# A change to a kernel

A Trainium2 kernel in raw Bass. Each change is traced through the code before it is run; then its result is given, and at the end why.

## The inputs

From the reference program:

~~~python
D_MODEL = 1024
BATCH = 1
SEQ = 512
DEPTH = 1
N_ATTN_HEADS = 8
HEAD_DIM = 64
ATTN_WIDTH = N_ATTN_HEADS * HEAD_DIM
POOL_WIDTH = D_MODEL - ATTN_WIDTH
POOL_WINDOWS = (2, 4, 8, 16)
N_POOL_GROUPS = len(POOL_WINDOWS)
POOL_GROUP = POOL_WIDTH // N_POOL_GROUPS
IN_WIDTH = 3 * ATTN_WIDTH + POOL_WIDTH
MOBA_BLOCK = 256
MOBA_TOPK = 3
QUERY_CHUNK = 32
D_FF = 4 * D_MODEL
EPS = 1e-6
N_MEM = 256
R_HEAD = 64
R_HEADS = D_MODEL // R_HEAD
R_WIDTH = R_HEADS * R_HEAD
R_LORA_W = 64
R_LORA_A = 64
R_LORA_G = 160
LNX_EPS = 64e-5
N_HEADS = 16
N_KV = 4
N_HG = N_HEADS // N_KV
CMP_BLOCK = 32
CMP_STRIDE = 16
CMP_HIDDEN = 256
SEL_BLOCK = 64
SEL_TOPK = 16
WINDOW = 512
Q_BLOCK = 32
FORCE_SCORE = 1e4
REL_BUCKETS = 32
REL_MAX_DIST = 128
CA_HEADS = 4
CA_HEAD_DIM = D_MODEL // CA_HEADS
D_FF_2 = 2816
CONV_W = 3
NORM_EPS = 1e-6
QK_EPS = 1e-6
RWKV_COLS = 3 * R_WIDTH + R_LORA_W + R_LORA_A + R_LORA_G
NSA_KV = N_KV * HEAD_DIM
GATE_COLS = 2 * D_MODEL
_drawn_inputs = setup_inputs
def setup_inputs(seed=0):
    out = dict(first_inputs(seed))
    for name, value in second_inputs(seed + 1).items():
        if name != "x":
            out[name + "_2"] = value
    return out
def setup_inputs(seed=0):
    import zlib
    import numpy as np
    out = dict(_drawn_inputs(seed))
    spreads = {}
    factors = {'norm_mix': 3.377,
     'pool_scale': 4.211,
     'norm_mlp': 2.721,
     'rel_bias_2': 195.312,
     'norm_mix_2': 4.297,
     'rwkv_w2_2': 4.836,
     'rwkv_a0_2': 4.141,
     'rwkv_kk_2': 44.296,
     'rwkv_ka_2': 5.61,
     'rwkv_lnx_w_2': 64.0,
     'rwkv_lnx_b_2': 64.0,
     'nsa_q_gain_2': 26.073,
     'nsa_k_gain_2': 26.021,
     'cmp_pe_k_2': 8.0,
     'cmp_pe_v_2': 26.664,
     'norm_cross_2': 8.0,
     'norm_mem_2': 8.0,
     'ca_q_gain_2': 8.0,
     'ca_k_gain_2': 8.0,
     'norm_ffn_2': 28.702,
     'ffn_conv_b_2': 38.498}
    for name, (base, spread) in spreads.items():
        noise = np.random.default_rng([zlib.crc32(name.encode()), seed]).standard_normal(out[name].shape)
        drawn = base * np.exp(spread * noise) if base else spread * noise
        out[name] = __import__('jax').numpy.asarray(drawn.astype(out[name].dtype))
    for name, factor in factors.items():
        out[name] = (out[name] * factor).astype(out[name].dtype)
    return out
~~~

## The kernel

This version passes the check below. Parts that the changes do not touch are left out, as marked.

~~~python
from contextlib import ExitStack
import concourse.bass as bass
import numpy as np
from concourse import mybir
F32 = mybir.dt.float32
F32R = mybir.dt.float32r
ACT = mybir.ActivationFunctionType
ALU = mybir.AluOpType
AX = mybir.AxisListType
P = 128
S = 512
D = 1024
DT_ = D // P
NT = S // P
HD = 64
# ... lines 16 to 21 left out
NKV = 4
HQ = 16
# ... lines 24 to 31 left out
RING = 4
SPLIT = 2
NA, NX = 3, 5
UNIT = 1024
# ... lines 36 to 69 left out
    at = 0
# ... lines 71 to 81 left out
VECS = {}
def vec_columns():
    at = 0
# ... lines 85 to 92 left out
class Core:
    def __init__(self, nc, ctx):
        self.nc, self.ctx = nc, ctx
        self.units = []
# ... lines 97 to 102 left out
    def sb(self, name, shape):
        return self.ctx.enter_context(self.nc.sbuf_tensor(name, shape, F32))
    def sem(self, name):
        return self.ctx.enter_context(self.nc.semaphore(name))
    def take_acc(self, n=1):
        a = self.n_acc
        self.n_acc += n
        return a
    def take_aux(self, n=1):
        a = self.n_aux
        self.n_aux += n
        return a
    def take_unit(self, acc, n=UNIT):
        self.units.append((len(self.units), n, acc, None))
        return len(self.units) - 1
    def take_split(self, acc, n=UNIT, last=True):
        self.units.append((len(self.units), n, acc, len(self.split)))
        self.n_used += 0 if last else 1
        self.split.append((len(self.units) - 1, acc, last, self.n_used))
        return len(self.split) - 1
    def bind_split(self, m, acc):
        g, _, last, used = self.split[m]
        self.split[m] = (g, acc, last, used)
        self.units[g] = (g, self.units[g][1], acc, m)
    def reserve(self, name, n):
        a = self.count.get(name, 0)
        self.count[name] = a + n
        return a
    def set_up(self):
        sem = self.sem
        self.acc_full = sem("acc_full")
        self.acc_drained = [sem(f"acc_drained{b}") for b in range(NA)]
        self.aux_full = sem("aux_full")
        self.aux_drained = [sem(f"aux_drained{b}") for b in range(NX)]
        self.w_loaded = [sem(f"w_loaded{i}") for i in range(RING)]
        self.w_hi_ready = sem("w_hi_ready")
        self.w_lo_ready = sem("w_lo_ready")
        self.split_used = sem("split_used")
# ... lines 141 to 146 left out
        self.xn_ready = sem("xn_ready")
# ... lines 148 to 167 left out
    def acc(self, t):
        return self.ps[:, t % NA, :]
    def aux(self, t):
        return self.ps[:, NA + t % NX, :]
    def wait_acc_full(self, eng, t):
        eng.wait_ge(self.acc_full, t + 1)
    def wait_acc_drained(self, eng, t):
        eng.wait_ge(self.acc_drained[t % NA], t // NA + 1)
    def open_acc(self, pe, t):
        if t >= NA:
            self.wait_acc_drained(pe, t - NA)
    def wait_aux_full(self, eng, t):
        eng.wait_ge(self.aux_full, t + 1)
    def wait_aux_drained(self, eng, t):
        eng.wait_ge(self.aux_drained[t % NX], t // NX + 1)
    def open_aux(self, pe, t):
        if t >= NX:
            self.wait_aux_drained(pe, t - NX)
# ... lines 186 to 189 left out
        _, acc, last, used = self.split[m]
# ... lines 191 to 207 left out
    def split_product(self, pe, out, units, src, wait=False, m=P):
        at = 0
# ... lines 210 to 225 left out
    def vec(self, name, i=0, lo=0, hi=P):
        c = VECS[name] + i
        return self.vecs[lo:hi, c:c + 1]
    def const(self, name, lo=0, hi=P):
        at, n = CONST[name]
        return self.consts[lo:hi, at:at + n]
# ... lines 232 to 234 left out
    def __init__(self, k):
        self.k = k
        k.stages.append(self)
    def sync(self, sp):
        pass
    def tensor(self, pe):
        pass
    def vector(self, dve):
        pass
    def scalar(self, act):
        pass
# ... lines 246 to 248 left out
    def __init__(self, k, t, n, eps, floor=False):
        self.k, self.t, self.n, self.eps, self.floor = k, t, n, eps, floor
        self.at = k.reserve("root", 1)
# ... lines 252 to 270 left out
class Norm(Stage):
    def __init__(self, k, src, dst, gain, wait_src, n=S, source=None, apart=False):
# ... lines 273 to 276 left out
        self.src, self.dst, self.gain, self.wait_src, self.n = src, dst, gain, wait_src, n
        self.t = None if apart else k.take_acc()
        self.root = InverseRoot(k, self.t, n, EPS)
        self.sq0 = k.reserve("square", DT_)
        self.used0 = k.reserve("used", DT_ - 1)
        self.ready0 = k.reserve("xn", DT_)
    def wait_dst(self, pe, j):
        pe.wait_ge(self.k.xn_ready, self.ready0 + j + 1)
    def move_mean(self):
        self.t = self.root.t = self.k.take_acc()
    def tile_vector(self, dve, j):
        pass
    def tile_scalar(self, act, j):
        k = self.k
        self.wait_src(act, j)
        if j >= 2:
            act.wait_ge(k.square_used, self.used0 + (max(1, j - 2) if self.gradual else j - 1))
        act.activation(k.square[:, j % 2, 0:self.n], self.src[:, j, :], ACT.Square).then_inc(k.square_ready, 1)
    def scalar(self, act):
        for j in range(DT_ - 1 if self.gradual else 0, DT_):
            self.tile_scalar(act, j)
        if not self.apart:
            self.root.guess(act)
    def tensor(self, pe):
        if not self.apart:
            self.mean(pe)
# ... lines 303 to 332 left out
class DeferredNorm(Stage):
    def __init__(self, k, name, x, gain, hi, lo, wait_src, source=None, power=1, squared=None):
        super().__init__(k)
        self.x, self.gain, self.hi, self.lo, self.wait_src, self.gradual = x, gain, hi, lo, wait_src, source is not None
# ... lines 337 to 341 left out
        self.lo_ready = k.sem(f"{name}_lo_ready")
# ... lines 343 to 349 left out
    def tile_scalar(self, act, j):
        self.high(act, j)
        self.square(act, j)
# ... lines 353 to 361 left out
    def tile_vector(self, dve, j):
        self.wait_hi(dve, j)
        dve.scalar_tensor_tensor(self.lo[:, j, :], self.x[:, j, :], self.k.vec(self.gain, j), self.hi[:, j, :].bitcast(F32),
                                 ALU.mult, ALU.subtract).then_inc(self.lo_ready, 1)
# ... lines 366 to 373 left out
    def vector(self, dve):
        for j in range(DT_ - 1 if self.gradual else 0, DT_):
            self.tile_vector(dve, j)
# ... lines 377 to 384 left out
    def mean(self, pe):
# ... lines 386 to 389 left out
        pe.matmul(k.aux(self.t), k.const("ones"), k.square[:, 3, :], start=True, stop=True).then_inc(k.aux_full, 1)
    def take(self, dve):
        k = self.k
        k.wait_aux_full(dve, self.t)
        dve.tensor_scalar(k.root_in[:, :], k.aux(self.t), EPS, None, ALU.add).then_inc(k.aux_drained[self.t % NX], 1)
    def guess(self, act):
# ... lines 396 to 398 left out
        act.activation(k.root_y[:, :], k.root_ln[:, :], ACT.Exp, scale=-0.5).then_inc(k.root_ready, 1)
    def refine(self, dve):
        k = self.k
        y, r, m = k.root_y[:, :], k.root[:, :], k.root_in[:, :]
        dve.wait_ge(k.root_ready, self.root0 + 1)
        k.after_dve(dve, dve.tensor_tensor(r, y, y, ALU.mult))
        k.after_dve(dve, dve.scalar_tensor_tensor(r, r, -0.5, m, ALU.mult, ALU.mult))
# ... lines 406 to 426 stand in the diff
        self.x, self.gain, self.both, self.hi, self.lo, self.wait_src = x, gain, both, hi, lo, wait_src
        self.factor, (self.inner_in, self.inner_y, self.inner) = factor, inner
        source.norm = self
        self.t = [k.take_aux() for _ in range(2)]
        self.hi_ready = k.sem(f"{name}_hi_ready")
        self.lo_ready = k.sem(f"{name}_lo_ready")
# ... lines 433 to 438 left out
    def wait_lo(self, eng, j):
        eng.wait_ge(self.lo_ready, j + 1)
    def tile_scalar(self, act, j):
# ... lines 442 to 445 left out
        act.activation(self.hi[:, j, :], self.x[:, j, :], ACT.Copy, scale=self.both[:, j:j + 1]).then_inc(self.hi_ready, 1)
        for b in range(2):
            if j >= 2:
                act.wait_ge(k.square_used, self.used0 + 2 * (j - 2) + b + 1)
            act.activation(k.square[:, b if j else 2 + b, :], self.x[:, j, :], ACT.Square,
                           scale=k.vec(self.gain, j) if b else 1.0).then_inc(k.square_ready, 1)
    def tile_vector(self, dve, j):
        self.wait_hi(dve, j)
        dve.scalar_tensor_tensor(self.lo[:, j, :], self.x[:, j, :], self.both[:, j:j + 1], self.hi[:, j, :].bitcast(F32),
                                 ALU.mult, ALU.subtract).then_inc(self.lo_ready, 1)
    def scalar(self, act):
        self.tile_scalar(act, DT_ - 1)
        self.k.act_tables(act, LN_EXP)
    def vector(self, dve):
        self.tile_vector(dve, DT_ - 1)
# ... lines 461 to 499 left out
        host.beside = self
        self.src, self.dst, self.gain, self.wait_src, self.n = src, dst, gain, wait_src, n
# ... lines 502 to 505 left out
        self.ready0 = k.reserve("xn", DT_)
    def wait_dst(self, eng, j):
        eng.wait_ge(self.k.xn_ready, self.ready0 + j + 1)
# ... lines 509 to 553 left out
class Project(Stage):
    def __init__(self, k, outs, src, wait_src, drains, groups=(8,), kind="features", m=P, n=S):
        super().__init__(k)
        self.src, self.wait_src, self.drains, self.groups, self.kind, self.m, self.n = (
            src, wait_src, drains, groups, kind, m, n)
        self.outs, self.begin = outs, None
        self.ts, self.us = [], []
        for _ in range(outs):
# ... lines 562 to 564 left out
    def tensor(self, pe):
        k = self.k
        total = sum(self.groups)
        for i, (t, units) in enumerate(zip(self.ts, self.us)):
# ... lines 569 to 590 left out
            mm.then_inc(k.acc_full, 1)
    def run(self, eng, name):
        for i, (t, drain) in enumerate(zip(self.ts, self.drains)):
# ... lines 594 to 597 left out
    def vector(self, dve):
        self.run(dve, "vector")
    def scalar(self, act):
        self.run(act, "scalar")
    def gpsimd(self, pool):
        self.run(pool, "gpsimd")
class SplitTiles(Stage):
    def __init__(self, k, name, src, hi, lo, wait_src, alone=False, lo_free=None, hosted=False):
        super().__init__(k)
        self.alone, self.lo_free, self.hosted = alone, lo_free, hosted
# ... lines 608 to 618 stand in the diff
    def high(self, act, j):
        self.wait_src(act, j)
        act.activation(self.hi[:, j, :], self.src[:, j, :], ACT.Copy).then_inc(self.hi_ready, 1)
# ... lines 622 to 628 stand in the diff
        for j in range(0, self.tiles, 1 if self.alone else 2):
            self.rest(pool, j)
    def vector(self, dve):
        if self.lo_free:
            self.lo_free(dve)
        for j in range(1, self.tiles, 2):
            if not self.alone:
                self.rest(dve, j)
class SplitStage(Stage):
    def __init__(self, k, after):
        super().__init__(k)
        self.ts, self.us = [], []
# ... lines 641 to 647 left out
        self.us.append([self.k.take_split(t, size, last=(i == len(sizes) - 1)) for i, size in enumerate(sizes)])
        return t
    def tensor(self, pe):
        pass
    def convert_first(self, eng, convert):
        if not self.begun:
            for u in self.us[0]:
                convert(eng, u)
    def convert_next(self, eng, convert, i):
        for u in self.us[i + 1] if i + 1 < len(self.us) else self.then.us[0] if self.then else []:
            convert(eng, u)
class Begin(SplitStage):
    def __init__(self, k, host=None, inside=False):
        super().__init__(k, None)
        self.host, self.inside = host, inside
        if host is not None:
            host.begin = self
    def vector(self, dve):
        if not self.inside:
            self.convert_rest(dve)
# ... lines 668 to 671 left out
    def scalar(self, act):
        if self.host is None:
            self.convert(act)
class Ahead(Stage):
    def __init__(self, k):
        super().__init__(k)
        self.us = [k.take_split(None) for _ in range(SPLIT)]
    def scalar(self, act):
        for u in self.us:
            self.k.convert_hi(act, u)
    def vector(self, dve):
        for u in self.us:
            self.k.convert_lo(dve, u)
class SplitProject(SplitStage):
    def __init__(self, k, outs, src, drains, groups=1, wait=True, after=None, deferred=False):
        super().__init__(k, after)
        self.src, self.drains, self.wait, self.norm, self.deferred = src, drains, wait, None, deferred
        self.beside = None
        for _ in range(outs):
# ... lines 691 to 700 left out
    def run(self, eng, name, convert):
        self.convert_first(eng, convert)
        for i, t in enumerate(self.ts):
# ... lines 704 to 721 left out
            if name in self.drains[i]:
                self.drains[i][name](eng, t)
# ... lines 724 to 728 left out
            if self.beside is not None:
                if name == "scalar":
                    self.beside.scalar_step(eng, i)
                else:
                    self.beside.vector_step(eng, i)
    def vector(self, dve):
# ... lines 735 to 740 stand in the diff
        act.activation(dst, k.acc(t)[0:m, 0:n], ACT.Copy, scale=scale).then_inc(k.acc_drained[t % NA], 1)
    return {"scalar": scalar}
def copy_tokens(k, dst, m, blocks=NT):
    def scalar(act, t):
        k.wait_acc_full(act, t)
        src = k.acc(t)[:, 0:blocks * m].rearrange("p (b m) -> p b m", m=m)
        act.activation(dst, src, ACT.Copy).then_inc(k.acc_drained[t % NA], 1)
    return {"scalar": scalar}
def scale_out(k, dst, gain):
    def scalar(act, t):
        k.wait_acc_full(act, t)
        act.activation(dst, k.acc(t), ACT.Copy, scale=gain).then_inc(k.acc_drained[t % NA], 1)
    return {"scalar": scalar}
def add_residual(k, x):
    def vector(dve, t):
        k.wait_acc_full(dve, t)
        dve.tensor_tensor(x, x, k.acc(t), ALU.add).then_inc(k.acc_drained[t % NA], 1)
    return {"vector": vector}
def scaled_out(k, dst, scale, root):
    def vector(dve, t):
        k.wait_acc_full(dve, t)
        dve.scalar_tensor_tensor(dst, k.acc(t), scale, root, ALU.mult, ALU.mult).then_inc(k.acc_drained[t % NA], 1)
    return {"vector": vector}
def add_scaled(k, x, root, tmp, dst=None):
    def vector(dve, t):
        k.wait_acc_full(dve, t)
        k.wait_acc_drained(dve, t - 2)
        k.after_dve(dve, dve.tensor_tensor(tmp, k.acc(t), root, ALU.mult))
        dve.tensor_tensor(x if dst is None else dst, x, tmp, ALU.add).then_inc(k.acc_drained[t % NA], 1)
    return {"vector": vector}
class Hidden:
    def __init__(self, k, hi, lo, tmp):
        self.k, self.hi, self.lo, self.tmp = k, hi, lo, tmp
# ... lines 774 to 776 left out
        self.lo_ready = k.sem("mlp_lo_ready")
    def drain(self, n):
        k = self.k
        relu, square = self.tmp[:, n % 2, :], self.tmp[:, 2 + n % 2, :]
        hi, lo = self.hi[n // 8 % 2][:, n % 8, :], self.lo[n // 8 % 2][:, n % 8, :]
# ... lines 782 to 798 left out
    def __init__(self, hidden, g):
        self.hidden, self.first = hidden, 8 * g
        self.hi, self.lo = hidden.hi[g % 2], hidden.lo[g % 2]
        self.drains = [hidden.drain(8 * g + i) for i in range(8)]
# ... lines 803 to 806 left out
class Load(Stage):
    def __init__(self, k, x, consts, vecs, weights):
        super().__init__(k)
        self.x, self.consts, self.vecs, self.w = x, consts, vecs, weights
    def sync(self, sp):
        k = self.k
        sp.dma_start(k.vecs[:, :], self.vecs).then_inc(k.vec_loaded, 16)
        for g, n, _, _ in k.units:
# ... lines 815 to 819 left out
            if g >= RING:
                _, _, acc, split = k.units[g - RING]
# ... lines 822 to 832 left out
        self.ts = [k.take_acc() for _ in range(4)]
# ... lines 834 to 873 left out
    def __init__(self, q, keys, values, table, gate=None, compressed=None, first=True, last=True, ready=()):
        self.q, self.keys, self.values, self.table, self.gate, self.compressed = q, keys, values, table, gate, compressed
        self.first, self.last, self.ready = first, last, ready
TRI = [0, 128, 384, 768]
TRI_N = 1280
# ... lines 879 to 883 left out
        self.units, self.dst, self.b = units, dst, buf
        self.acc0, self.aux0 = k.n_acc, k.n_aux
        sem = lambda s: k.sem(f"{name}_{s}")
# ... lines 887 to 897 left out
        self.pair, self.t_order, self.t_at, self.t_count = [], [], {}, [0, 0]
# ... lines 899 to 950 left out
        ident = self.k.const("ident")
# ... lines 952 to 1013 left out
        b, at = self.b, slice(2 * i, 2 * i + 2)
# ... lines 1015 to 1105 left out
        self.q, self.keys, self.table, self.gates, self.mx, self.wait_q, self.waits = (
            q, keys, table, gates, mx, wait_q, waits)
        self.wait_table = wait_table
        self.ts = [k.take_aux() for _ in range(4)]
        self.shifted = k.sem("compressed_shifted")
        self.p_ready = k.sem("compressed_probs")
        self.done = k.sem("compressed_scaled")
# ... lines 1113 to 1115 left out
        for half in range(2):
# ... lines 1117 to 1156 left out
    def scalar(self, act):
        act.wait_ge(self.shifted, 1)
        x = row(self.table)
        act.activation(x, x, ACT.Exp).then_inc(self.p_ready, 1)
class ProjectNorm(Stage):
    def __init__(self, k, outs, src, wait_src, raw, dst, gain, mean, span=1, n=S, eps=EPS, beside=None):
        super().__init__(k)
        self.outs, self.src, self.wait_src, self.raw, self.dst, self.gain, self.mean, self.span, self.n = (
            outs, src, wait_src, raw, dst, gain, mean, span, n)
        self.ts, self.us, self.mt, self.roots, self.beside = [], [], [], [], beside
# ... lines 1167 to 1178 left out
        self.ready0 = k.reserve("xn", outs)
    def wait_dst(self, eng, i):
        eng.wait_ge(self.k.xn_ready, self.ready0 + i + 1)
# ... lines 1182 to 1230 left out
        for a, root in enumerate(self.roots):
# ... lines 1232 to 1242 left out
        self.operands, self.line, self.line_dram, self.wide_dram, self.wide, self.comp, self.wait_wide = (
            operands, line, line_dram, wide_dram, wide, comp, wait_wide)
        self.ts = [k.take_acc() for _ in range(2)]
# ... lines 1246 to 1253 left out
        for half, t in enumerate(self.ts):
# ... lines 1255 to 1260 left out
        for half, t in enumerate(self.ts):
# ... lines 1262 to 1287 left out
    def __init__(self, k, outs, src, raw, dst, gain, mean, span=1, after=None, ahead=None, beside=None, filler=None):
        super().__init__(k, after)
        self.outs, self.src, self.raw, self.dst, self.gain, self.mean, self.span = outs, src, raw, dst, gain, mean, span
        self.mt, self.roots, self.ahead, self.beside = [], [], len(ahead.us) if ahead else 0, beside
# ... lines 1292 to 1307 left out
        self.ready0 = k.reserve("xn", outs)
    def wait_dst(self, eng, i):
        eng.wait_ge(self.k.xn_ready, self.ready0 + i + 1)
# ... lines 1311 to 1382 left out
        self.ready = k.sem("table_operands_ready")
# ... lines 1384 to 1403 left out
class Blocks(Stage):
    def __init__(self, k, host, src, raw_ready, staged, closed):
        super().__init__(k)
        host.beside = self
        self.src, self.raw_ready, self.staged, self.closed = src, raw_ready, staged, closed
# ... lines 1409 to 1412 left out
    def place(self, dve, b):
        k = self.k
        self.raw_ready(dve, b)
        first = VECS[("pe_k", "pe_v")[b]]
# ... lines 1417 to 1436 left out
    def vector(self, dve):
        self.place(dve, 1)
class Compress(Stage):
# ... lines 1440 to 1525 left out
    def scalar_step(self, act, i):
# ... lines 1527 to 1531 left out
        if i == 1:
# ... lines 1533 to 1538 left out
            for e in range(2):
                row = slice(32 * e, 32 * e + NCMP)
                ins = act.activation(self.values[row], k.aux(self.vt)[row, 0:256].rearrange("p (g d) -> p g d", d=HD), ACT.Copy)
            ins.then_inc(k.aux_drained[self.vt % NX], 1)
        if i == 3:
# ... lines 1544 to 1546 left out
            act.activation(y, y, ACT.Exp, scale=-0.5).then_inc(self.scalar_done, 1)
    def vector_step(self, dve, i):
        k = self.k
        m, y, r = (self.key_norm[:, n, :] for n in (1, 2, 3))
        if i == 3:
            k.wait_aux_full(dve, self.mt)
            dve.tensor_scalar(m, k.aux(self.mt)[:, 0:124], EPS, None, ALU.add).then_inc(k.aux_drained[self.mt % NX], 1)
        if i == 4:
# ... lines 1555 to 1557 left out
            k.after_dve(dve, dve.scalar_tensor_tensor(r, r, 1.5, y, ALU.add, ALU.mult))
            dve.scalar_tensor_tensor(self.keys, self.keys_raw, k.vec("k_gain", 0), r, ALU.mult, ALU.mult).then_inc(
                self.vector_done, 1)
    def wait_done(self, eng):
# ... lines 1562 to 1581 stand in the diff
        self.g, self.wait = g, wait
    def vector(self, dve):
        self.wait(dve)
        self.k.after_dve(dve, dve.tensor_scalar(row(self.g), row(self.g), 0.5, 0.5, ALU.mult, ALU.add))
class DirectTiles(SplitTiles):
    def __init__(self, k, name, src, hi, lo, wait_src, hosted=False):
        super().__init__(k, name, src, hi, lo, wait_src, alone=True, hosted=hosted)
    def gpsimd(self, pool):
        pass
    def vector(self, dve):
        for j in range(0 if self.hosted else self.tiles):
            self.rest(dve, j)
class Gated(SplitStage):
    FIRST, EACH = 1, 2
    def __init__(self, k, y, xn, merged, tanh, wait_merged, after=None):
        super().__init__(k, after)
        self.y, self.xn, self.merged, self.tanh, self.wait_merged = y, xn, merged, tanh, wait_merged
        for _ in range(2 * DT_):
            self.take()
        self.gt, self.bt = self.ts[0:DT_], self.ts[DT_:]
    def tensor(self, pe):
        k = self.k
        for i, t in enumerate(self.ts):
            k.open_acc(pe, t)
            k.split_product(pe, k.acc(t), self.us[i], self.xn if i < DT_ else self.y, wait=(i % DT_ == 0))
    def hosted(self, i):
        at = self.EACH * (i - self.FIRST)
# ... lines 1609 to 1635 left out
class RwkvInputs(SplitStage):
    def __init__(self, k, xn, rkv, zwa, zg, aa, bb, end, lora, tmp, stream, normed, after=None):
# ... lines 1638 to 1714 left out
    def tensor(self, pe):
        k = self.k
        pick, spread = self.tmp["pick"], self.tmp["spread"]
# ... lines 1718 to 2298 left out
    def __init__(self, k, host, name, src, hi, lo, wait_src, first=2):
        super().__init__(k, name, src, hi, lo, wait_src, alone=True)
        host.hosted, self.first = self, first
    def scalar(self, act):
        pass
# ... lines 2304 to 2309 left out
    def __init__(self, k, src, dst):
        self.k, self.src, self.dst = k, src, dst
        self.ts, self.us = [], []
# ... lines 2313 to 2329 left out
    def wait(self, eng, i):
        self.k.wait_acc_drained(eng, self.ts[i])
# ... lines 2332 to 2525 left out
    def __init__(self, k, name, dst, src, waits):
        super().__init__(k)
        self.dst, self.src, self.waits = dst, src, waits
        self.done = k.sem(name)
# ... lines 2530 to 2533 left out
    def wait_done(self, eng):
        eng.wait_ge(self.done, 16)
class Alibi(Stage):
    def __init__(self, k, table):
        super().__init__(k)
        self.table = table
        self.ready = k.sem("alibi_ready")
    def scalar(self, act):
        k = self.k
        act.wait_ge(k.const_loaded, 16)
        for h in range(H1):
            act.activation(self.table[:, h, :], k.const("neg_dist"), ACT.Copy,
                           scale=float(2.0 ** (-8.0 * (h + 1) / H1))).then_inc(self.ready, 1)
class Store(Stage):
    def __init__(self, k, out, wait_x):
        super().__init__(k)
        self.out, self.wait_x = out, wait_x
        self.stored = k.sem("out_stored")
# ... lines 2552 to 2556 left out
class Buffers:
    def __init__(self, view, slots, ct, small):
        slots = [view(at, [TRI_N]) for at in slots]
        self.p, self.pt = (slots[0:2], slots[2:4]), slots[4:6]
        self.ct = view(ct, [S], parts=64)
        self.negmax, self.sum, self.inv = (view(small + 16 * i, [2, 2 * NT]) for i in range(3))
class CrossBuffers:
    def __init__(self, view, at):
        self.p = view(at, [2, NT * N_MEM])
        self.pt = view(at + 2048, [2 * S])
        self.max, self.negmax, self.sum, self.inv = (view(at + 3072 + 8 * i, [2, NT]) for i in range(4))
def build(nc, x, consts, vecs, weights, bucket, rel, rel_last, mem, lora_in, out):
    with ExitStack() as ctx:
# ... lines 2570 to 2573 left out
        k.w_hi = ctx.enter_context(nc.sbuf_tensor("w_hi", [P, SPLIT, UNIT], F32R))
        k.w_lo = ctx.enter_context(nc.sbuf_tensor("w_lo", [P, SPLIT, UNIT], F32R))
# ... lines 2576 to 2583 left out
        with nc.sbuf_tensor("arena", [P, ARENA], F32) as arena:
# ... lines 2585 to 2590 left out
        def view_r(name, at, shape):
            assert at + int(np.prod(shape)) <= ARENA, (at, shape)
            with ExitStack() as place:
                if at:
                    place.enter_context(nc.sbuf_tensor(f"below_{name}", [P, at], F32))
# ... lines 2596 to 2607 left out
        xn = view(4096, [DT_, S])
# ... lines 2609 to 2611 left out
        def tiles(ap):
            return lambda j: ap[:, j, :]
# ... lines 2614 to 2617 left out
        v1 = view(16384, [NT, S])
        u1 = view(18432, [4, 16 + S])
        sums = view(20544, [2, 16 + S])
        mixed = view(21600, [4, S])
# ... lines 2622 to 2645 stand in the diff
                                  lambda j, e, p=p: v1[:, j, p * P + e * HD:p * P + (e + 1) * HD],
                                  lambda e, p=p: alibi[:, 2 * p + e, :], ready=ready))
        begin_out = Begin(k)
# ... lines 2649 to 2665 left out
        for g in range(1, 5):
            last = down[-1] if down else up[-1]
            if g < 4:
                last = SplitProject(k, 8, xs, hidden[g].drains, wait=False, after=last)
# ... lines 2670 to 2713 left out
        xs6 = SplitTiles(k, "gate_input", xn, view_r("gate_input_hi", 0, [DT_, S]),
                         view_r("gate_input_lo", 24576, [DT_, S]),
                         lambda e, j: (scan.wait_end(e), load_xn.wait_done(e)), alone=True, hosted=True)
# ... lines 2717 to 2721 left out
        ys = SplitTiles(k, "rwkv_y", rr, view_r("rwkv_y_hi", 12288, [DT_, S]), view_r("rwkv_y_lo", 30272, [DT_, S]),
                        lambda e, c: br.wait_out(e, c), alone=True, hosted=True)
        br = RwkvGated(k, scan, zg, inp.zg_ready, rr, vv, view(30272, [DT_, S]), kk, xs6, ys, merged, table_rows, begin_gated)
        wide = view(8192, [HQ, S])
        q2 = view(16384, [DT_, S])
        kd = [view(24576 + 2048 * i, [NKV, S]) for i in range(2)]
        vs = [view(28672 + 1024 * i, [NT, 256]) for i in range(2)]
        comp = view(30720, [HQ, NT * NCMP])
        comp_line = view(30720, [HQ * NT * NCMP + 1])
        gate = view(32704, [NT, 48])
        kraw = [view(32896 + 1024 * i, [2, S]) for i in range(2)]
        kc, vc = view(28672, [2, S]), view(29696, [2, S])
        staged = (view(32896, [16, 124]), row(k.square)[:, 0:16 * 124].rearrange("p (a b) -> p a b", b=124))
        chid, keys_raw, key_norm = view(37224, [2, 249]), view(37724, [124]), view(38232, [4, 124])
        craw, ctmp = view(32896, [2, 256], parts=124), view(33408, [2, 256], parts=124)
        keys, values = view(37848, [124]), view(37972, [NKV, HD], parts=64)
        buf2 = Buffers(view, [0, TRI_N, 2 * TRI_N] + [32896 + TRI_N * i for i in range(3)], 36736, 3840)
        tb = BiasTables(k, table_rows, view(36200, [1024], parts=HQ), line_dram, wide_dram, wide, comp,
                        lambda e: k.wait_acc_full(e, br.ts[-1]))
        pkv = SplitProject(k, 4, xs6, [copy_out(k, (kc, vc)[i // 2][:, i % 2, :]) for i in range(4)], wait=False, after=br)
        ahead = Ahead(k)
        blocks = Blocks(k, pkv, (kc, vc), lambda e, b: k.wait_acc_drained(e, pkv.ts[2 * b + 1]), staged,
                        chid[:, 1, 248:249])
        def gate_tanh():
            def scalar(act, t):
                k.wait_acc_full(act, t)
                act.activation(gate, k.acc(t)[:, 0:NT * 48].rearrange("p (b m) -> p b m", m=48), ACT.Tanh,
                               scale=0.5).then_inc(k.acc_drained[t % NA], 1)
# ... lines 2750 to 2754 left out
        nq = SplitProjectNorm(k, DT_ + 4, xs6, lambda i: q2[:, i, :] if i < DT_ else kraw[(i - DT_) // 2][:, i % 2, :],
                              lambda i: q2[:, i, :] if i < DT_ else kraw[(i - DT_) // 2][:, i % 2, :],
                              lambda i: gain8[:, 0:1] if i < DT_ else k.vec("k_gain", 1 + (i - DT_) // 2), "head_mean",
                              ahead=ahead, beside=cmp_)
# ... lines 2759 to 2776 stand in the diff
                                      lambda j, e, b=b, g=g: vs[b][:, j, g * HD:(g + 1) * HD],
                                      lambda e, pair=pair: wide[:, 2 * pair + e, :], gate=gate[:, :, at:at + 4:3],
                                      compressed=(comp_line[:, 2 * pair * NT * NCMP:], values[:, slot, :]) if b == 0 else None,
                                      first=(b == 0), last=(b == 1), ready=ready if b == 0 else ()))
        begin_gated2 = Begin(k)
        at2 = Attention(k, "nsa", pairs, lambda p: q2[:, p, :], buf2)
        load_x = Move(k, "x_back", k.x, x_dram, [save_x.wait_done, lambda e: at2.wait_out(e, DT_ - 1)])
        mem_t = view(32768, [DT_, N_MEM])
        load_mem = Move(k, "mem_loaded", mem_t, mem, [lambda e: at2.wait_out(e, DT_ - 1)])
        xs7 = DirectTiles(k, "gate2_input", xn, view_r("gate2_input_hi", 8192, [DT_, S]),
# ... lines 2787 to 2790 left out
        bn = Gated(k, ys2, xs7, merged, tanh, lambda e: [k.wait_acc_drained(e, t) for t in br.bt], after=begin_gated2)
        ms = SplitTiles(k, "merged", merged, view_r("merged_hi", 16384, [DT_, S]), view_r("merged_lo", 4096, [DT_, S]),
                        lambda e, c: e.wait_ge(k.merged_ready, c + 1))
        def add_half(i):
            def vector(dve, t):
# ... lines 2796 to 2798 left out
                dve.scalar_tensor_tensor(k.x[:, i, :], k.acc(t), 0.5, k.x[:, i, :], ALU.mult, ALU.add).then_inc(
                    k.acc_drained[t % NA], 1)
# ... lines 2801 to 2803 left out
        xn32 = view(8192, [DT_, S])
# ... lines 2805 to 2813 left out
        pq3 = SplitProjectNorm(k, 8, xs8, tiles(q3), tiles(q3), lambda i: k.vec("ca_q_gain", i % 2), "ones256", span=2,
                               after=begin_cross, filler=mv)
# ... lines 2816 to 2828 left out
        def scaled_gain(dve):
            dve.tensor_scalar(gain8[:, :], k.vec("q_gain"), 0.125, None, ALU.mult).then_inc(gain_ready, 1)
            first, second = (k.vecs[:, VECS[n]:VECS[n] + DT_] for n in ("norm_final", "norm_mix_2"))
# ... lines 2832 to 2836 left out
        def _(sp):
# ... lines 2838 to 2840 left out
        def _(pe):
# ... lines 2842 to 2844 left out
        def _(dve):
# ... lines 2846 to 2850 left out
        def _(act):
# ... lines 2852 to 2854 left out
        def _(pool_engine):
# ... lines 2856 to 2858 left out
def tiled(w, m=P):
    kt = w.shape[0] // P
    return [w[:, i:i + m].reshape(kt, P, -1).transpose(1, 0, 2).reshape(P, -1) for i in range(0, w.shape[1], m)]
def cut_units(tile, sizes):
    out, at = [], 0
    for n in sizes:
# ... lines 2865 to 2874 stand in the diff
    units += up[0:8]
    for g in range(1, 5):
        units += up[8 * g:8 * g + 8] + [t[g - 1] for t in down]
    w2 = a["w_in_2"][0]
    mixer = tiled(w2[:, 0:RWKV_COLS])
# ... lines 2880 to 2884 left out
    part = {}
# ... lines 2886 to 2893 left out
    units += tiled(part["kc"]) + tiled(part["vc"]) + queries[0:SPLIT] + tiled(part["g"], 48)
    for s in "kv":
        units += list(a[f"cmp_w1_{s}_2"][0].reshape(4, 4, P, 256).transpose(0, 2, 1, 3).reshape(4, P, 1024))
    ck = a["cmp_w2_k_2"][0].reshape(2, P, HD)
# ... lines 2898 to 2904 stand in the diff
    units += tiled(wkv[:, 0:1024]) + tiled(a["ca_wq_2"][0]) + tiled(wkv[:, 1024:2048]) + tiled(a["ca_wo_2"][0])
    up = a["ffn_up_2"][0]
    for gw, bw in zip(tiled(up[:, 0:D_FF2]), tiled(up[:, D_FF2:])):
# ... lines 2908 to 2953 left out
~~~

## The check

Each version is built for the chip and then run in the instruction-level simulator with its race detector on. The run must end, and the outputs must be finite and agree with the reference within bounds. A version can fail by a data race, a semaphore race, a deadlock, NaN or inf, wrong values, a read of memory that it has not written, or a refusal by the build. The simulator fills memory that was never written with NaN and refuses most reads of bytes that still belong to an earlier tile.

## Change 1, to the kernel above

~~~diff
--- before.py
+++ after.py
@@ -406,21 +406,6 @@
         k.after_dve(dve, dve.scalar_tensor_tensor(r, r, 1.5, y, ALU.add, ALU.mult))
         if self.squared is not None:
             k.after_dve(dve, dve.tensor_tensor(self.squared, r, r, ALU.mult))
-class Normalized(Stage):
-    def __init__(self, k, src, dst, gain, root, beside):
-        super().__init__(k)
-        self.src, self.dst, self.gain, self.root = src, dst, gain, root
-        beside.norm = self
-        self.ready0 = k.reserve("xn", DT_)
-    def wait_dst(self, eng, j):
-        eng.wait_ge(self.k.xn_ready, self.ready0 + j + 1)
-    def tile_scalar(self, act, j):
-        pass
-    def tile_vector(self, dve, j):
-        dve.scalar_tensor_tensor(self.dst[:, j, :], self.src[:, j, :], self.k.vec(self.gain, j), self.root,
-                                 ALU.mult, ALU.mult).then_inc(self.k.xn_ready, 1)
-    def vector(self, dve):
-        self.tile_vector(dve, DT_ - 1)
 class TwinNorm(Stage):
     def __init__(self, k, name, x, gain, both, hi, lo, wait_src, source, factor, inner):
         super().__init__(k)
@@ -608,11 +593,12 @@
         self.src, self.hi, self.lo, self.wait_src = src, hi, lo, wait_src
         self.tiles = src.shape[1]
         self.hi_ready = k.sem(f"{name}_hi_ready")
-        self.lo_ready = [k.sem(f"{name}_lo_even_ready"), k.sem(f"{name}_lo_odd_ready")]
+        self.lo_ready = [k.sem(f"{name}_lo_{part}_ready") for part in (("all",) if alone else ("even", "odd"))]
     def wait_hi(self, eng, j):
         eng.wait_ge(self.hi_ready, j + 1)
     def wait_lo(self, eng, j):
-        eng.wait_ge(self.lo_ready[j % 2], j // 2 + 1)
+        n = len(self.lo_ready)
+        eng.wait_ge(self.lo_ready[j % n], j // n + 1)
     def scalar(self, act):
         for j in range(0 if self.hosted else self.tiles):
             self.high(act, j)
@@ -622,7 +608,7 @@
     def rest(self, eng, j):
         self.wait_hi(eng, j)
         eng.tensor_tensor(self.lo[:, j, :], self.src[:, j, :], self.hi[:, j, :].bitcast(F32), ALU.subtract).then_inc(
-            self.lo_ready[j % 2], 1)
+            self.lo_ready[j % len(self.lo_ready)], 1)
     def gpsimd(self, pool):
         if self.lo_free:
             self.lo_free(pool)
@@ -735,6 +721,101 @@
         self.run(dve, "vector", self.k.convert_lo)
     def scalar(self, act):
         self.run(act, "scalar", self.k.convert_hi)
+class SplitTokens(SplitStage):
+    WIDE, HALF = 256, 4
+    def __init__(self, k, src, drains, after, lo_used=None):
+        super().__init__(k, after)
+        self.src, self.drains = src, drains
+        self.lo_used = k.sem(lo_used) if lo_used else None
+        self.root_tokens = None
+        for _ in drains:
+            pair = [k.take_acc(), k.take_acc()]
+            self.ts.append(pair)
+            self.us += [[k.take_split(pair[1], UNIT, last=(half == 1))] for half in range(2)]
+    def wait_lo_used(self, eng):
+        eng.wait_ge(self.lo_used, 1)
+    def product(self, pe, t, b, c, half, kind):
+        k, src = self.k, self.src
+        at, u = self.HALF * half + c, self.u
+        w = (k.w_lo if kind == "hi lo" else k.w_hi)[:, u % SPLIT, :].rearrange("p (c m) -> p c m", m=self.WIDE)
+        x = src.lo if kind == "lo hi" else src.hi
+        first, last = (("hi hi", "lo hi"), ("lo hi", "hi lo"))[half]
+        return pe.matmul(k.acc(t)[:, (b % 2) * self.WIDE:(b % 2 + 1) * self.WIDE], x[:, at, b * P:(b + 1) * P], w[:, c, :],
+                         start=(half == 0 and b % 2 == 0 and c == 0 and kind == first),
+                         stop=(half == 1 and b % 2 == 1 and c == self.HALF - 1 and kind == last))
+    def tensor(self, pe):
+        k = self.k
+        if self.root_tokens is not None:
+            self.root_tokens.tensor(pe)
+        for i, (unit,) in enumerate(self.us):
+            half, banks = i % 2, self.ts[i // 2]
+            self.u = unit
+            pe.wait_ge(k.w_lo_ready, unit + 1)
+            if half == 0:
+                for n, t in enumerate(banks):
+                    k.open_acc(pe, t)
+                    for b in (2 * n, 2 * n + 1):
+                        for c in range(self.HALF):
+                            for kind in ("hi hi", "hi lo", "lo hi"):
+                                mm = self.product(pe, t, b, c, half, kind)
+                mm.then_inc(k.split_used, 1)
+                continue
+            for b in range(NT):
+                for c in range(self.HALF):
+                    mm = self.product(pe, banks[b // 2], b, c, half, "lo hi")
+            if i == len(self.us) - 1 and self.lo_used is not None:
+                mm.then_inc(self.lo_used, 1)
+            for n, t in enumerate(banks):
+                for b in (2 * n, 2 * n + 1):
+                    for c in range(self.HALF):
+                        for kind in ("hi hi", "hi lo"):
+                            mm = self.product(pe, t, b, c, half, kind)
+                mm.then_inc(k.acc_full, 1)
+    def scalar(self, act):
+        self.convert_first(act, self.k.convert_hi)
+        for i in range(len(self.us)):
+            self.convert_next(act, self.k.convert_hi, i)
+            for n in range(2 if i % 2 else 0):
+                self.drains[i // 2](act, self.ts[i // 2][n], n)
+    def vector(self, dve):
+        if self.root_tokens is not None:
+            self.root_tokens.vector(dve)
+        self.convert_first(dve, self.k.convert_lo)
+        for i in range(len(self.us)):
+            self.convert_next(dve, self.k.convert_lo, i)
+    def wait_done(self, eng):
+        for pair in self.ts:
+            for t in pair:
+                self.k.wait_acc_drained(eng, t)
+class RootTokens:
+    def __init__(self, k, dst, wait_root):
+        self.k, self.dst, self.wait_root, self.t = k, dst, wait_root, k.take_aux()
+    def tensor(self, pe):
+        k = self.k
+        k.open_aux(pe, self.t)
+        self.wait_root(pe)
+        for b in range(NT):
+            mm = pe.transpose(k.aux(self.t)[:, b * P:(b + 1) * P], k.root[:, b * P:(b + 1) * P], k.const("ident"))
+        mm.then_inc(k.aux_full, 1)
+    def vector(self, dve):
+        k = self.k
+        k.wait_aux_full(dve, self.t)
+        dve.tensor_copy(self.dst, k.aux(self.t)[:, 0:3 * P + 1:P]).then_inc(k.aux_drained[self.t % NX], 1)
+    def wait(self, eng):
+        self.k.wait_aux_drained(eng, self.t)
+def wide_tokens(k, dst, root=None):
+    def scalar(act, t, n):
+        k.wait_acc_full(act, t)
+        src = k.acc(t).rearrange("p (b m) -> p b m", m=256)
+        if root is None:
+            act.activation(dst[:, 2 * n:2 * n + 2, :], src, ACT.Copy).then_inc(k.acc_drained[t % NA], 1)
+            return
+        root.wait(act)
+        for b in range(2):
+            at = 2 * n + b
+            ins = act.activation(dst[:, at, :], src[:, b, :], ACT.Copy, scale=root.dst[:, at:at + 1])
+        ins.then_inc(k.acc_drained[t % NA], 1)
+    return scalar
 def copy_out(k, dst, scale=1.0, m=P, n=S):
     def scalar(act, t):
         k.wait_acc_full(act, t)
@@ -1562,20 +1643,22 @@
         eng.wait_ge(self.vector_done, 3)
         self.k.wait_aux_drained(eng, self.vt)
 class Spread(Stage):
-    def __init__(self, k, src, dst, waits):
+    def __init__(self, k, src, dst, wait):
         super().__init__(k)
-        self.src, self.dst, self.waits = src, dst, waits
-        self.done = k.sem("keys_spread")
+        self.src, self.dst, self.wait = src, dst, wait
+        self.first, self.rest = k.sem("first_keys_spread"), k.sem("other_keys_spread")
     def gpsimd(self, pool):
-        for b in range(2):
-            for g in range(NKV):
-                self.waits[b](pool, g // 2)
-                e = g % 2
+        self.wait(pool)
+        for g in range(NKV):
+            e = g % 2
+            for b in range(2):
                 for half in range(2):
                     pool.dma_start(self.dst[b][half * HD:(half + 1) * HD, g, :],
-                                   self.src[b][e * HD:(e + 1) * HD, g // 2, :]).then_inc(self.done, 16)
-    def wait_done(self, eng):
-        eng.wait_ge(self.done, 16 * 16)
+                                   self.src[b][e * HD:(e + 1) * HD, g // 2, :]).then_inc(self.rest if g else self.first, 16)
+    def wait_first(self, eng):
+        eng.wait_ge(self.first, 4 * 16)
+    def wait_rest(self, eng):
+        eng.wait_ge(self.rest, 12 * 16)
 class Gates(Stage):
     def __init__(self, k, g, wait):
         super().__init__(k)
@@ -2622,24 +2705,23 @@
         alibi = view(23648, [H1, S])
         buf1 = Buffers(view, [27744 + TRI_N * i for i in range(6)], 35424, 35936)
         begin1 = Begin(k)
-        xn32 = view(31840, [DT_, S])
         n1 = DeferredNorm(k, "first_input", k.x, "norm_mix", view_r("first_input_hi", 4096, [DT_, S]),
                           view_r("first_input_lo", 27744, [DT_, S]),
                           lambda eng, j: eng.wait_ge(k.x_loaded[j // 2], 16))
         pq = SplitProject(k, 8, n1, [scaled_out(k, qk[:, i, :], 0.125 if i < 4 else 1.0, k.root[:, :]) for i in range(8)],
                           after=begin1, deferred=True)
-        nv = Normalized(k, k.x, xn32, "norm_mix", k.root[:, :], pq)
         al = Alibi(k, alibi)
         pu = SplitProject(k, 4, n1, [scaled_out(k, u1[:, i, 16:16 + S], 1.0, k.root[:, :]) for i in range(4)], wait=False,
                           after=pq)
-        pv = Project(k, 4, tiles(xn32), nv.wait_dst,
-                     [copy_tokens(k, v1[:, :, i * P:(i + 1) * P], P) for i in range(4)], kind="tokens")
+        roots = RootTokens(k, view(38800, [NT]), lambda pe: k.wait_acc_drained(pe, pq.ts[0]))
+        pv = SplitTokens(k, n1, [wide_tokens(k, v1[:, :, i * 256:(i + 1) * 256], roots) for i in range(2)], after=pu)
+        pv.root_tokens = roots
         pool = Pool(k, u1, sums, mixed, cat, pu.ts)
         pairs = []
         for p in range(H1 // 2):
             ready = [lambda pe, p=p: k.wait_acc_drained(pe, pq.ts[p]),
                      lambda pe, p=p: k.wait_acc_drained(pe, pq.ts[4 + p]),
-                     lambda pe, p=p: k.wait_acc_drained(pe, pv.ts[p])]
+                     lambda pe, p=p: [k.wait_acc_drained(pe, t) for t in pv.ts[p // 2]]]
             if p == 0:
                 ready.append(lambda pe: pe.wait_ge(al.ready, H1))
             pairs.append(HeadPair(qk[:, p, :], qk[:, 4 + p, :],
@@ -2759,18 +2841,18 @@
         cmx = view(36060, [2, HQ * NT])
         cs = CompressedSoftmax(k, q2, keys, comp, gate, cmx, nq.wait_dst,
                                cmp_.wait_done, tb.wait_ready)
-        spread = Spread(k, kraw, kd, [lambda e, g, b=b: (k.wait_acc_full(e, nq.ts[-1]), nq.wait_dst(e, DT_ + 2 * b + g)) for b in range(2)])
-        pvs = [Project(k, 2, tiles(xn), lambda pe, c: None,
-                       [copy_tokens(k, vs[b][:, :, i * P:(i + 1) * P], P) for i in range(2)], kind="tokens")
-               for b in range(2)]
+        pvs = SplitTokens(k, xs6, [wide_tokens(k, vs[b]) for b in range(2)], after=nq, lo_used="gate_input_lo_used")
+        spread = Spread(k, kraw, kd, lambda e: (pvs.wait_lo_used(e), nq.wait_dst(e, DT_ + 3)))
         pairs = []
         for pair in range(DT_):
             g = pair // 2
             slot = (g % 2) * 2 + g // 2
             ready = []
             if pair == 0:
-                ready = [lambda pe: nq.wait_dst(pe, 7), spread.wait_done, lambda pe: pe.wait_ge(cs.done, 1),
-                         lambda pe: [k.wait_acc_drained(pe, t) for p_ in pvs for t in p_.ts]]
+                ready = [lambda pe: nq.wait_dst(pe, 7), spread.wait_first, lambda pe: pe.wait_ge(cs.done, 1),
+                         pvs.wait_done]
+            if pair == 2:
+                ready = [spread.wait_rest]
             for b in range(2):
                 at = 6 * pair + 1 + b
                 pairs.append(HeadPair(q2[:, pair, :], kd[b][:, g, :],
@@ -2865,10 +2947,13 @@
         out.append(tile[:, at * P:(at + n) * P])
         at += n
     return out
+def token_units(w):
+    wide = [w[:, i:i + 256].reshape(2, 4, P, 256).transpose(0, 2, 1, 3).reshape(2, P, 1024) for i in range(0, w.shape[1], 256)]
+    return [half for pair in wide for half in pair]
 def stream(a):
     units = []
     w = a["w_in"][0]
-    units += tiled(w[:, 0:1024]) + tiled(w[:, 1536:2048]) + tiled(w[:, 1024:1536])
+    units += tiled(w[:, 0:1024]) + tiled(w[:, 1536:2048]) + token_units(w[:, 1024:1536])
     units.append(a["w_pool"][0].transpose(1, 0, 2).reshape(P, 4 * P))
     units += tiled(a["w_out"][0])
     up, down = tiled(a["w_up"][0]), [cut_units(t, (8, 8, 8, 8)) for t in tiled(a["w_down"][0])]
@@ -2898,7 +2983,7 @@
     ck = np.concatenate([ck, ck], axis=2).transpose(1, 0, 2).reshape(P, 256)
     cv = a["cmp_w2_v_2"][0].reshape(2, P, HD).transpose(1, 0, 2).reshape(P, 128)
     units += queries[SPLIT:SPLIT + 1] + [np.concatenate([ck, cv], axis=1)] + queries[SPLIT + 1:]
-    units += tiled(part["ks"]) + tiled(part["kw"]) + tiled(part["vs"]) + tiled(part["vw"])
+    units += tiled(part["ks"]) + tiled(part["kw"]) + token_units(part["vs"]) + token_units(part["vw"])
     units += tiled(part["m1"]) + tiled(a["w_branch_nsa_2"][0])
     units += tiled(a["w_mix_out_2"][0])
     wkv = a["ca_wkv_2"][0]
~~~

### Trace

1. Hunks in order.
 - `Normalized` is removed, with its `xn` reservation.
 - `SplitTiles.lo_ready` becomes one semaphore when `alone`, else two.
 - `rest` indexes it by `j % len(...)`.
 - `SplitTokens`, `RootTokens` and `wide_tokens` are added (acc banks, one aux bank, `split_used`, `lo_used`).
 - `Spread` takes one wait, puts g outermost and uses two semaphores, 4 DMAs and 12 DMAs.
 - The first layer loses `xn32`/`nv`, `pv` becomes `SplitTokens`, and root columns go to `view(38800, [NT])`.
 - The second layer makes `pvs` one `SplitTokens` over `xs6`. Pair 0 waits `wait_first`, pair 2 waits `wait_rest`.
 - `token_units` replaces `tiled` for the value weights.

2. Single `lo_ready`. For j=0, 3, 7 with n=1 the thresholds are 1, 4, 8 on one semaphore. In `gpsimd` an `alone` stage runs every j, and the `vector` loop skips it. `DirectTiles` empties `gpsimd` and uses DVE alone. Each printed path has one incrementing engine, so the counts are met in order. Hosted callers are left out.

3. Weight layout. `reshape(2, 4, P, 256).transpose(0, 2, 1, 3)` puts row 512·half + 128·c + p at partition p, columns 256c onward. `product` uses `at = 4*half + c` and `w[:, c, :]`, so the contraction rows agree. Width 512 gives 4 units against two drains times two halves. `vs` and `vw`, 256 wide, give 2 + 2. Each unit is 1024 floats, equal to `UNIT`.

4. PSUM flags. Bank 0 holds b=0 in columns 0–255 and b=1 in 256–511. `start` is true only at half 0, b=0, c=0, "hi hi". That clears the bank's bits, so the first b=1 write (no start) finds clear bits and overwrites, as the Trainium skill's PSUM page states for a second group in disjoint columns. Half 1 has no start and accumulates. Bank 1 does the same from b=2. `stop` falls on b odd, c=3, "hi lo", the last kind issued. A 256-column fp32 output is 1 KiB, half a bank. This closes.

5. Split accounting. Half 0 is taken with `last=False`, and its last matmul increments `split_used`. Half 1 is last and bound to `pair[1]`, whose `acc_full` comes after n=0's. With SPLIT=2, converting us[2] needs us[0] used, and us[3] needs us[1] used. ACT at i=1 converts us[2] and drains pair 0. PE opening pair 1 needs acc t-1 and t drained (NA=3), both reachable. No cycle appears.

6. Root columns. PE waits `acc_drained` of `pq.ts[0]`, whose `scaled_out` drain on DVE reads `k.root` after the refinement. The transpose puts root[0, 128b+p] at partition p, column 128b. `0:3 * P + 1:P` picks columns 0, 128, 256, 384, four values for `[NT]`. ACT waits the aux drain before using the scale. DVE runs `root_tokens.vector` after `pu`, while PE needs only `pq`'s drain, so this does not lock. A single-source PSUM copy by DVE is legal. Existing views reach 38232+496=38728; 38804 against ARENA rests on a left-out line.

7. First-layer lifetimes. `pv` now reads `n1.lo` at 27744..31840, which `buf1` overlays. Its probabilities derive from score products that PE issues after `pv`, and the skill says matmuls start and complete in program order. This closes. The address of `cat` against `n1.hi` at 4096..8192 is left out.

8. `lo_used` against `kd`. `xs6.lo` is 24576..28672, and `kd` is 24576 and 26624, 2048 each: the same bytes. The increment sits on the last "lo hi" matmul of i=3. After it only "hi hi" and "hi lo" follow, reading `src.hi` at 0..4096. Earlier `lo` reads are older PE matmuls. `Spread` waits this and then `nq.wait_dst(DT_+3)`. The write into `kd` is ordered.

9. The source side of `Spread`. `kraw[0]` is 32896..33920 and `kraw[1]` is 33920..34944. `buf2` slots are 0, 1280, 2560, 32896, 34176, 35456. By `Buffers`, `p` takes slots[0:2] and slots[2:4], and `pt` takes slots[4:6]. So p[1][1] is 32896..34176, lying over all of `kraw[0]` and 256 columns of `kraw[1]`. pt[0] is 34176..35456, over 768 columns of `kraw[1]`. Is every read of `kraw` finished before attention writes there?

10. Old order: `wait_done` at 16*16 in pair 0 covered all sixteen DMAs before any score. New order: g=0 issues four DMAs on `first`; g=1, 2, 3 issue twelve on `rest`. Pair 0's list is `nq.wait_dst(pe, 7)`, `spread.wait_first` (64), `cs.done`, `pvs.wait_done`. None contains `rest`. g=1 reads `kraw[b][64:128, 0, :]`, and g=2 and 3 read tile 1, floats 33408..33920 and 34432..34944. Attention for `DT_` pairs times two branches makes 16 HeadPairs. `wait_rest` comes at pair 2, HeadPair index 4. HeadPairs 0 to 3 alternate or reuse `p`, and need `pt` for the value product, HeadPairs 0 to 2 writing 34176 onward before that wait.

11. Could something else order it? The skill's DMA page says only the full completion count shows a DMA has finished, and that issuing order does not. `first` reaching 64 says nothing of the twelve later transfers. `pvs.wait_done` concerns ACT drains, `cs.done` the compressed softmax; neither follows the Pool DMAs. Attention's own lines are partly left out, but its arguments carry no `spread` handle except these `ready` entries. The suspicion stands: DMA reads of `kraw` run unordered against engine writes of `pt` and `p`.

12. The destination side is sound: pairs 0 and 1 use g=0, and pairs 2 onward use g≥1 after `wait_rest`. Only the overlay is exposed.

13. Weighing. Arithmetic, flags, split counts and `lo_used` close. The arena bound is open but unsupported as a fault. The missing order between twelve `kraw` reads and the early attention writes over 32896..34944 exists on every schedule, so a data race report is the forecast. Wrong keys would be its consequence.

Verdict before the run: it fails with a data race (chance of passing: 10 in 100).

### Result

The version failed with a data race.

~~~text
RaceCondition: Single-core race (core 0)
WRITE(arena) without proper synchronization with prior op READ(arena) that updates other_keys_spread to 64, but this WRITE only waited on other_keys_spread >= 0. The prior op is SDMA packets on SWDGE queue 0 (qPoolDynamic) engines 0,1,2,3,4,5,6,7,8,9,10,11,12,13,14,15 (#17 on engine 0).
Prior Instruction I-20032 :  PL DMACopy out=[dt.float32@arena_set+2517248:[[38908, 64], [1, 512]]] in=[dt.float32@arena_set+2524032:[[38908, 64], [1, 512]]] queue=qPoolDynamic mode=Copy oob_is_err=True cce_op=AluOpType.bypass single_packet=False ant_dge_precooked=False  update:S[other_keys_spread]+=16
Current Instruction I-15546 : DVE TENSOR_TENSOR_REDUCE_ADD_MIN out=[dt.float32@arena_set+33664:[[38908, 128], [1, 512]], dt.float32@arena_set+3855:[[38908, 128], [1, 1]]] in=[dt.float32@ps_set+1536:[[4096, 128], [1, 512]], dt.float32@arena_set+8704:[[38908, 128], [1, 512]], 300000000000000000000000000000000000000, -1] isa_opcode=174 verify=True op_name=TENSOR_TENSOR_REDUCE_ADD_MIN rd1_en=True subdim=0 shape=CustomDveShape.TTSS imm2=0.0 row=1 perf_max=0 stateful=False 
~~~

## Trying a fix

Steps 10 and 11 found it. `other_keys_spread` 64 marks the g=1, b=1, half=1 DMA, reading `kraw[1]` from 33920; the DVE writes 33664..34176 in slot 32896 for pair 0. Pair 0 must hold `wait_rest`, since its buffers overlay `kraw`; pair 2 is too late.

~~~diff
--- before.py
+++ after.py
@@ -2850,8 +2850,6 @@
             ready = []
             if pair == 0:
-                ready = [lambda pe: nq.wait_dst(pe, 7), spread.wait_first, lambda pe: pe.wait_ge(cs.done, 1),
-                         pvs.wait_done]
-            if pair == 2:
-                ready = [spread.wait_rest]
+                ready = [lambda pe: nq.wait_dst(pe, 7), spread.wait_first, spread.wait_rest,
+                         lambda pe: pe.wait_ge(cs.done, 1), pvs.wait_done]
             for b in range(2):
                 at = 6 * pair + 1 + b
~~~

PE now waits for 64 and 192 before pair 0's scores, so the softmax writes that follow them come after all sixteen reads of `kraw`. The counts match four and twelve DMAs. Pool needs only `lo_used` and `nq`, both earlier than attention, so no cycle appears. The arena row of 38908 floats covers 38804. A hidden fault in later, left-out stages remains the main risk. Chance of passing: 86 in 100.

The patched version passed the check.

The pass confirms that waiting `spread.wait_rest` in pair 0 closes the reported race; the patched version was not run on a chip. It adds little order beyond what the overlay needs. By the slot list, the first HeadPair's scores go to slots 0 and 1280, clear of `kraw`, and they now wait too; but `pt[0]` and the slot at 32896, both used within pair 0, need all twelve reads done. So the change's overlap of the twelve transfers with pairs 0 and 1 was not safe over these buffers, and the two semaphores no longer stagger anything. That PE takes the `ready` waits before a pair's scores rests on left-out lines. `SplitTokens` stays. Another place to mend is the slot list of `buf2`; the printed code does not show whether the arena has room for that.

## Why change 1 failed

An engine's write to a buffer laid over the source of a transfer must be ordered after the transfer's reads. That transfer's full completion count gives this order, as the Trainium skill's DMA page has it; `first_keys_spread` counts only four DMAs issued earlier, so its 64 says nothing of the reads of the twelve that follow. Before the change, `spread.wait_done` at `16 * 16` in pair 0 protected these bytes. On a chip a late transfer could copy scores or probabilities as keys (not run).

The trace in hindsight. The forecast of a data race was right, and steps 9 to 11 decided it. Step 10 leaned on left-out attention lines for which HeadPair uses which buffer; the printed write, with `wide[:, 1, :]` as its bias, bears out a pair 0 writer. The `pt[0]` overlap is not in the message; the patched version orders it too, but no run tested it alone. Step 6 left `ARENA` open: the row pitch 38908 holds the view ending at 38804. The patched version keeps `SplitTokens` and passes, which supports steps 3 to 8 in the simulator.

To carry over. When one completion wait is split so that part of a set of DMAs is awaited later, check the source buffers as well as the destinations: list every buffer laid over the source and find the first write there against the later wait.
